# A change to a kernel

A Trainium2 kernel in Tile. Each change is traced through the code before it is run; then its result is given, and at the end why.

## The inputs

From the reference program:

~~~python
D_MODEL = 1024
BATCH = 1
SEQ = 256
DEPTH = 2
N_MIXERS = 2
N_SSM_LAYERS = (DEPTH + 1) // 2
N_ATT_LAYERS = DEPTH // 2
SSM_WIDTH = D_MODEL // 2
SSM_CH = 16
SSM_GROUPS = SSM_WIDTH // SSM_CH
SSM_STATE = 64
DT_MIN, DT_MAX = 1e-3, 1e-1
HEAD_DIM = 64
N_HEADS = D_MODEL // HEAD_DIM
N_KV_HEADS = N_HEADS // 4
KV_GROUP = N_HEADS // N_KV_HEADS
IDX_HEADS = max(4, D_MODEL // 128)
IDX_DIM = 64
TOPK_MAX = 256
Q_BLOCK = 128
ROPE_THETA = 10000.0
ATT_SPLITS = (N_HEADS * HEAD_DIM, N_KV_HEADS * HEAD_DIM, N_KV_HEADS * HEAD_DIM,
              IDX_HEADS * IDX_DIM, IDX_DIM, IDX_HEADS)
ATT_IN_COLS = sum(ATT_SPLITS)
D_FF = 4 * D_MODEL
NORM_EPS = 1e-6
DEPTH_2 = 1
SSD_EXPAND = 2
D_INNER = SSD_EXPAND * D_MODEL
SSD_HEAD_DIM = 64
SSD_HEADS = D_INNER // SSD_HEAD_DIM
SSD_GROUPS = 8
D_STATE = 128
SSD_CONV = 4
SSD_CHUNK = 128
SSD_CONV_DIM = D_INNER + 2 * SSD_GROUPS * D_STATE
SSD_NORM_GROUP = D_INNER // SSD_GROUPS
ATTN_WINDOWS = (128, 512, 2048)
ATTN_BLOCK = 128
def setup_inputs(seed=0):
    out = dict(first_inputs(seed))
    for name, value in second_inputs(seed + 1).items():
        if name != "x":
            out[name + "_2"] = value
    return out
def setup_inputs(seed=0):
    import zlib
    import numpy as np
    out = dict(_drawn_inputs(seed))
    spreads = {}
    factors = {'ssm_lam_re': 49.958,
     'norm1_g_2': 2.832,
     'ssd_conv_b_2': 8.0,
     'd_skip_2': 21.654,
     'ssd_norm_g_2': 4.318,
     'q_norm_g_2': 8.0,
     'k_norm_g_2': 8.0,
     'norm2_g_2': 3.214,
     'ffn_conv_b_2': 8.0}
    for name, (base, spread) in spreads.items():
        noise = np.random.default_rng([zlib.crc32(name.encode()), seed]).standard_normal(out[name].shape)
        drawn = base * np.exp(spread * noise) if base else spread * noise
        out[name] = __import__('jax').numpy.asarray(drawn.astype(out[name].dtype))
    for name, factor in factors.items():
        out[name] = (out[name] * factor).astype(out[name].dtype)
    return out
~~~

## The kernel

This version passes the check below. Parts that the changes do not touch are left out, as marked.

~~~python
import heapq
import math
from contextlib import ExitStack
import numpy as np
import concourse.bass as bass
import concourse.tile as tile
from concourse import mybir
from concourse._compat import with_exitstack
F32 = mybir.dt.float32
F32R = mybir.dt.float32r
I32 = mybir.dt.int32
BF16 = mybir.dt.bfloat16
AF = mybir.ActivationFunctionType
OP = mybir.AluOpType
AX = mybir.AxisListType
PSUM = bass.MemoryType.PSUM
T = 256
DM = 1024
KD = DM // 128
FF = 4096
WU = 1024
MAGIC = 12582912.0
NEG = -1e30
# ... lines 24 to 29 stand in the diff
MORE = 1
FF2 = 2816
NFT2 = FF2 // 128
@with_exitstack
def kernel_body(ctx: ExitStack, tc: tile.TileContext, d: dict, out: bass.AP, stages=None):
    nc = tc.nc
    act, dve, pe, pool = nc.scalar, nc.vector, nc.tensor, nc.gpsimd
    load, small = nc.sync.dma_start, nc.gpsimd.dma_start
    const = ctx.enter_context(tc.tile_pool(name="const", bufs=1))
    act_p = ctx.enter_context(tc.tile_pool(name="acts", bufs=1))
    nrm_p = ctx.enter_context(tc.tile_pool(name="nrm", bufs=2))
    sm_p = ctx.enter_context(tc.tile_pool(name="sm", bufs=4))
    raw_p = ctx.enter_context(tc.tile_pool(name="raw", bufs=4))
    w_p = ctx.enter_context(tc.tile_pool(name="w", bufs=8))
    ps_mm = ctx.enter_context(tc.tile_pool(name="ps_mm", bufs=4, space=PSUM))
    ps_acc = ctx.enter_context(tc.tile_pool(name="ps_acc", bufs=2, space=PSUM))
    ident = const.tile([128, 128], F32, name="ident")
    load(ident, d["c_ident"])
    x = act_p.tile([128, 2, DM], F32, name="x")
    def load_x():
        for h in range(2):
            load(x[:, h, :], d["x"][0, h * 128:(h + 1) * 128, :])
    mhalf = const.tile([128, 8], F32, name="mhalf")
    dve.memset(mhalf, -0.5)
    xTh = act_p.tile([128, 2, KD, 128], F32R, name="xTh")
    xTl = act_p.tile([128, 2, KD, 128], F32R, name="xTl")
    HS = (slice(0, 128), slice(128, 256))
    def mm_tile():
        return ps_mm.tile([128, 512], F32, tag="mm", name="mm")
    def acc_tile():
        return ps_acc.tile([128, 1024], F32, tag="acc", name="acc")
    clock = [0.0, 0]
    pend = []
# ... lines 63 to 69 left out
    def after(delay, fn):
        it = Later(clock[0] + delay, fn)
        clock[1] += 1
        heapq.heappush(pend, (it.due, clock[1], it))
        return it
# ... lines 75 to 78 left out
    def need(*items):
        for it in items:
            while it is not None and not it.done:
                due, _, nx = heapq.heappop(pend)
                clock[0] = max(clock[0], due)
                nx.run()
    def split(hi, lo, src):
        act.copy(hi, src)
# ... lines 87 to 90 left out
    stream = {"plan": [], "at": 0, "units": [], "sent": 0, "got": 0, "done": 0}
# ... lines 92 to 107 left out
        raw = raw_p.tile([128, WU], F32, tag="raw", name="raw")
        hi = wp.tile([128, WU], F32R, tag="wh", name="wh")
# ... lines 110 to 117 left out
    def planned(w, r0, nr, c0, ncol):
        per = WU // ncol
        for k in range(0, nr, per):
            m = min(per, nr - k)
            yield k, m, w[(r0 + k) * 128:(r0 + k + m) * 128, c0:c0 + ncol].rearrange("(k p) n -> p k n", p=128)
    def plan(w, r0, nr, c0, ncol):
        stage = stream["stage"]
        stream["plan"].append((id(w), r0, nr, c0, ncol))
        for k, m, src in planned(w, r0, nr, c0, ncol):
            stream["units"].append([src, None, None, stage, None])
    def block(w, r0, nr, c0, ncol):
        assert stream["plan"][stream["at"]] == (id(w), r0, nr, c0, ncol), (stream["plan"][stream["at"]], r0, nr, c0, ncol)
        stream["at"] += 1
        units = []
        per = WU // ncol
        for k in range(0, nr, per):
            m = min(per, nr - k)
            i = stream["got"]
            stream["got"] += 1
            while stream["sent"] <= i:
                send()
            wh, wl = stream["units"][i][1:3]
            units += [(k + j, wh[:, j, :], wl[:, j, :], j == m - 1) for j in range(m)]
        pump()
        return units
# ... lines 143 to 149 left out
    def tok_mms(dst, aTh, aTl, h, units, k0=0, first=True, last=True, final=None):
        n = units[0][1].shape[1]
        cuts = [(a, min(n, a + 512)) for a in range(0, n, 512)]
        for i, (k, wh, wl, end) in enumerate(units):
            for m, (lhs, rhs) in enumerate(((aTh, wh), (aTh, wl), (aTl, wh))):
                for a, b in cuts:
                    pe.matmul(dst[:, a:b], half(lhs, k0 + k, h), rhs[:, a:b],
                              start=first and i == 0 and m == 0, stop=last and i == len(units) - 1 and m == 2)
            if (h == 1) if final is None else final:
                consumed(end)
            tick(n * 0.00127)
    def feat_mms(dst, aTh, aTl, units, c0, final=False):
        for i, (k, wh, wl, end) in enumerate(units):
            for m, (lhs, rhs) in enumerate(((wh, aTh), (wh, aTl), (wl, aTh))):
                pe.matmul(dst.rearrange("p (h t) -> p h t", h=2), lhs[:, c0:c0 + 128], rhs[:, :, k, :],
# ... lines 165 to 168 left out
    def gain_rows(src):
        g = nrm_p.tile([128, DM], F32, tag="gain", name="gain", bufs=2)
        load(g, src.partition_broadcast(128))
        return g
    HALVES = (slice(0, 512), slice(512, 1024))
    squared = [None]
    def row_rstd(src):
        ss = sm_p.tile([128, 3], F32, tag="ss", name="ss")
        junk = nrm_p.tile([128, 512], BF16, tag="junk", name="junk", bufs=1)
        for i, cs in enumerate(HALVES):
            squared[0] = act.activation(junk, src[:, cs], AF.Square, accum_out=ss[:, i:i + 1])
# ... lines 180 to 184 left out
    def transposes(src, n=4):
        tp = mm_tile()
# ... lines 187 to 190 left out
    def to_T(hi, lo, src, h, nk, plain=None):
        for a in range(0, nk, 4):
            tv = transposes(src[:, a * 128:(a + 4) * 128]).rearrange("p (k t) -> p k t", t=128)
            if plain is not None:
                act.copy(plain[a // 4][:, :, HS[h]], tv)
            else:
                split(hi[:, h, a:a + 4, :], lo[:, h, a:a + 4, :], tv)
    def pre_norm(h, gain, delay, plain=None):
        r = row_rstd(x[:, h, :])
        xs = nrm_p.tile([128, DM], F32, tag="xs", name="xs")
        for cs in HALVES:
            dve.scalar_tensor_tensor(xs[:, cs], x[:, h, cs], r, gain[:, cs], OP.mult, OP.mult)
        xready[h] = after(delay, lambda: to_T(xTh, xTl, xs, h, KD, plain))
    xready = [None, None]
    def post_norm(h, acc, gain):
        r = row_rstd(acc)
        t = nrm_p.tile([128, DM], F32, tag="xs", name="pn_t")
        for cs in HALVES:
            dve.scalar_tensor_tensor(t[:, cs], acc[:, cs], r, gain[:, cs], OP.mult, OP.mult)
            dve.tensor_tensor(x[:, h, cs], x[:, h, cs], t[:, cs], OP.add)
    def add_x(h, acc, scale=None):
        for cs in HALVES:
            if scale is None:
                dve.tensor_tensor(x[:, h, cs], x[:, h, cs], acc[:, cs], OP.add)
            else:
                dve.scalar_tensor_tensor(x[:, h, cs], acc[:, cs], scale, x[:, h, cs], OP.mult, OP.add)
# ... lines 217 to 223 left out
    def mlp_plan(i):
        w1, w2 = W["mlp_w1"][i], W["mlp_w2"][i]
        for c in range(EARLY):
            plan(w1, 0, KD, c * 512, 512)
        for c in range(EARLY, NC):
            plan(w1, 0, KD, c * 512, 512)
            plan(w2, (c - EARLY) * 4, 4, 0, DM)
        plan(w2, (NC - EARLY) * 4, 4 * EARLY, 0, DM)
    def mlp(i, fin, hook):
        w1, w2 = W["mlp_w1"][i], W["mlp_w2"][i]
        acc = [acc_tile() for _ in range(2)]
        with tc.tile_pool(name=f"mlp{i}", bufs=2) as mp:
            def hid_tiles():
                return [mp.tile([128, 2, 4, 128], F32R, tag=t, name=t, bufs=3) for t in ("hh", "hl")]
            hid, hdl = {}, {}
            early = [block(w1, 0, KD, c * 512, 512) for c in range(EARLY)]
            for h in range(2):
                need(xready[h])
                for c in range(EARLY):
                    if h == 0:
                        hid[c] = hid_tiles()
                    ps = mm_tile()
                    tok_mms(ps, xTh, xTl, h, early[c])
                    r = relu2(mp, ps)
                    hdl[c, h] = after(2.0, lambda c=c, h=h, r=r: to_T(hid[c][0], hid[c][1], r, h, 4))
            for c in range(EARLY, NC):
                units = block(w1, 0, KD, c * 512, 512)
                hid[c] = hid_tiles()
                for b in range(0, 4, 2):
                    ps = mm_tile()
                    for e in range(2):
                        feat_mms(ps[:, e * T:(e + 1) * T], xTh, xTl, units, (b + e) * 128, b + e == 3)
# ... lines 256 to 258 left out
                units = block(w2, p * 4, 4, 0, DM)
                for h in range(2):
                    need(hdl.get((p, h)))
                    tok_mms(acc[h], *hid[p], h, units, 0, p == 0, False)
                if c == 4:
                    hook()
            units = block(w2, (NC - EARLY) * 4, 4 * EARLY, 0, DM)
            for h in range(2):
                for j in range(EARLY):
                    tok_mms(acc[h], *hid[NC - EARLY + j], h, [(k - 4 * j, a, b, e) for k, a, b, e in units[4 * j:4 * j + 4]],
                            0, False, j == EARLY - 1)
                fin(h, acc[h])
    def s5(hook):
        w_in, w_glu, w_out = d["ssm_w_in"][0], d["ssm_w_glu"][0], d["ssm_w_out"][0]
# ... lines 273 to 275 left out
        pp = st.enter_context(tc.tile_pool(name="s5", bufs=1, side="right"))
        rst = ExitStack()
        rp = rst.enter_context(tc.tile_pool(name="s5r", bufs=3, side="right"))
# ... lines 279 to 297 left out
        for c, nm in enumerate(("ssm_b_re", "ssm_b_im")):
            small(bnat[:, c], d[nm][0].rearrange("(s e) p c -> (e p) s c", e=2))
        cnat = wslot("wh").rearrange("p (c f e q) -> p c f e q", c=2, f=4, e=2)
        for c, nm in enumerate(("ssm_c_re", "ssm_c_im")):
# ... lines 302 to 305 left out
        for k in range(0, KD, 2):
            t = raw_p.tile([128, WU], F32, tag="raw", name="win")
            load(t.rearrange("p (k n) -> p k n", n=512),
                 w_in[k * 128:(k + 2) * 128, :].rearrange("(k p) n -> p k n", p=128))
# ... lines 310 to 316 left out
        tp = mm_tile()
# ... lines 318 to 325 left out
        need(*xready)
        def project(f):
            ps = mm_tile()
            for k in range(KD):
                pe.matmul(ps[:, :T], win[k][:, f * 128:(f + 1) * 128], xTf[k // 4][:, k % 4, :],
                          start=k == 0, stop=k == KD - 1)
            act.copy(u[:, f], ps[:, :T])
        def turn_C():
            for c in range(2):
                tp = mm_tile()
# ... lines 336 to 410 left out
        for c in range(2):
            tp = mm_tile()
# ... lines 413 to 415 left out
            act.copy(BT[:, c], tp.rearrange("p (f q) -> p f q", q=128))
# ... lines 417 to 420 left out
        def drive(i):
            bu = bus[i] = acc_tile().rearrange("p (e c t) -> p c e t", c=2, e=2)
# ... lines 423 to 461 left out
        def turn_in(i):
            bu, cs, sn = bus.pop(i), cosT[i], sinT[i]
            t1, t2, z1, z2, p3, p4 = prods[i] = [
                rp.tile([128, 2, T], F32, tag=f"r{n}", name=f"r{n}", bufs=2 if n in (2, 3) else 3) for n in range(6)]
            dve.tensor_tensor(t1, bu[:, 0], cs, OP.mult)
            dve.tensor_tensor(t2, bu[:, 1], sn, OP.mult)
            pool.tensor_tensor(t1, t1, t2, OP.add)
            dve.tensor_tensor(p3, bu[:, 1], cs, OP.mult)
            dve.tensor_tensor(p4, bu[:, 0], sn, OP.mult)
            pool.tensor_tensor(p3, p3, p4, OP.subtract)
        def turn_out(i):
            cs, sn = cosT[i], sinT[i]
# ... lines 474 to 478 left out
            dve.tensor_tensor(t1, z1, cs, OP.mult)
            dve.scalar_tensor_tensor(t2, z2, -1.0, sn, OP.mult, OP.mult)
            dve.tensor_tensor(p3, z1, sn, OP.mult)
            dve.tensor_tensor(p4, z2, cs, OP.mult)
            prods[i] = ((0, t1), (0, t2), (1, p3), (1, p4))
        def emit_y(i):
            f4 = i // 2
            if i % 2 == 0:
                yps[f4] = mm_tile()
            for e in range(2):
                s4, qs = rows(i, e)
                for n, (c, pr) in enumerate(prods[i]):
# ... lines 491 to 504 left out
        for i in range(8):
# ... lines 506 to 510 left out
            if i == 7:
                for g in (acc_tile(), acc_tile()):
                    gps += [g[:, cs] for cs in HALVES]
# ... lines 514 to 527 left out
        for h in range(2):
            acc = acc_tile()
            for k in range(4):
                for cs in HALVES:
                    pe.matmul(acc[:, cs], v[k][:, HS[h]], wo[k][:, cs], start=k == 0, stop=k == 3)
            tick(6.9)
            fin(h, acc)
        base_w["cap"] = 8
        st.close()
    def rope(dst, tmp, src, cos, sin, nh):
        cb = cos[:, None, :].to_broadcast([128, nh, 64])
        dve.tensor_tensor(dst, src, cb, OP.mult)
        for a, b in ((0, 32), (32, 0)):
            sb = sin[:, None, a:a + 32].to_broadcast([128, nh, 32])
            dve.tensor_tensor(tmp[:, :, a:a + 32], src[:, :, b:b + 32], sb, OP.mult)
        dve.tensor_tensor(dst, dst, tmp, OP.add)
    def heads(t):
        return t.rearrange("p (n e) -> p n e", e=64)
    def dsa_plan():
        w_in, w_out = W["att_w_in"][0], W["att_w_out"][0]
        for n in range(2):
            plan(w_in, 0, KD, 1536 + 292 * n, 292)
        for c0 in (1024, 0, 512):
            plan(w_in, 0, KD, c0, 512)
        plan(w_out, 0, KD, 0, DM)
    def dsa(hook):
        w_in, w_out = W["att_w_in"][0], W["att_w_out"][0]
        st = ExitStack()
        sp = st.enter_context(tc.tile_pool(name="dsa", bufs=1))
        rp = st.enter_context(tc.tile_pool(name="dsat", bufs=2))
        cosr = sp.tile([128, 2, 64], F32, name="cosr")
        sinr = sp.tile([128, 2, 64], F32, name="sinr")
        base = sp.tile([128, T], F32, name="base")
        load(cosr, d["c_cos"])
        load(sinr, d["c_sin"])
        load(base, d["c_base"])
        pj = sp.tile([128, 2, 584], F32, name="pj")
        wis = sp.tile([128, 2, 8], F32, name="wis")
# ... lines 566 to 569 left out
        kT = sp.tile([128, 4, T], F32, name="kT")
        qT = sp.tile([128, 2, 8, 128], F32, name="qT")
        NK = (128, 256)
        ti, tk, tq, tix = {}, {}, {}, {}
        def idx_T(h, io):
            iof = io.rearrange("p n e -> p (n e)")
            act.copy(qiT[:, h], transposes(iof[:, :512]).rearrange("p (j t) -> p j t", t=128))
            act.copy(kiT[:, HS[h]], transposes(iof[:, 512:640], 1)[:, :128])
            nk = NK[h]
            per = 512 // nk
            sco = rp.tile([128, T], F32, tag="sco", name="sco")[:, :nk]
            def scores(j0):
                need(*[ti[i] for i in range(h)])
                pss = [mm_tile().rearrange("p (j s) -> p j s", s=nk) for _ in range(2)]
                for j in range(j0, j0 + per):
                    for e in range(2):
                        es = slice(e * 64, e * 64 + 64)
                        pe.matmul(pss[e][:, j - j0, :], qiT[es, h, j, :], kiT[es, :nk], start=True, stop=True,
                                  tile_position=(e * 64, 0))
                clock[0] += per * 2 * nk * 0.0017
                rels = []
                for e in range(2):
                    rel = rp.tile([128, per, nk], F32, tag="PT", name="rel")
                    act.activation(rel, pss[e], AF.Relu)
                    rels.append(rel)
                for j in range(j0, j0 + per):
                    for e in range(2):
                        hd = 2 * j + e
                        w = wis[:, h, hd:hd + 1]
                        if hd == 0:
                            dve.tensor_scalar(sco, rels[e][:, j - j0], w, None, OP.mult)
                        else:
                            dve.scalar_tensor_tensor(sco, rels[e][:, j - j0], w, sco, OP.mult, OP.add)
            def topk(j0):
                scores(j0)
                bs = base[:, T - nk:]
                dve.scalar_tensor_tensor(sco, bs, 1e30, sco, OP.add, OP.add)
                m8 = rp.tile([128, 8], F32, tag="m8", name="m8")
                for _ in range(8):
                    dve.max(m8, sco)
                    dve.match_replace(sco, m8, sco, TAKEN)
                dve.tensor_scalar(sco, sco, TAKEN, 1e30, OP.is_equal, OP.mult)
                dve.tensor_tensor(bias[:, h, :nk], sco, bs, OP.add)
            if h == 0:
                tix[h] = after(1.5, lambda: topk(0))
            else:
                def first():
# ... lines 617 to 635 stand in the diff
                ps = mm_tile()
                tok_mms(ps, xTh, xTl, h, units)
                fn(h, ps)
        def on_kv(h, ps):
            act.copy(kv[:, h], ps)
            kr = rp.tile([128, 4, 2, 64], F32, tag="S", name="kr")
            kt = rp.tile([128, 4, 64], F32, tag="rt", name="kt", bufs=1)
            rope(kr[:, :, 0, :], kt, heads(kv[:, h, :256]), cosr[:, h], sinr[:, h], 4)
# ... lines 644 to 649 stand in the diff
                qt = rp.tile([128, 8, 64], F32, tag="rt", name="qt", bufs=1)
                rope(qr, qt, heads(ps), cosr[:, h], sinr[:, h], 8)
                tq[h, n] = after(3.6, lambda: act.copy(
                    qT[:, h, n * 4:n * 4 + 4],
                    transposes(qr.rearrange("p n e -> p (n e)")).rearrange("p (j t) -> p j t", t=128)))
            return fn
        oh, ol = xTh, xTl
        fins = {}
        def att(h, n):
            need(ti[h])
            while not tix[h].done:
                need(tix[h])
            need(tq[h, n // 2], *[tk[i] for i in range(h + 1)])
            nk = NK[h]
            aps = acc_tile().rearrange("p (e j s) -> p e j s", e=2, j=2)
            S = rp.tile([128, 4, T], F32, tag="S", name="S")[:, :, :nk]
            mx = rp.tile([128, 4], F32, tag="mx", name="mx")
            den = rp.tile([128, 4], F32, tag="den", name="den")
            for j in range(2):
                for e in range(2):
                    es = slice(e * 64, e * 64 + 64)
                    pe.matmul(aps[:, e, j, :nk], qT[es, h, 2 * n + j, :], kT[es, n, :nk], start=True, stop=True,
                              tile_position=(e * 64, 0))
            clock[0] += 4 * nk * 0.0017
            for j in range(2):
                for e in range(2):
                    i = 2 * j + e
                    dve.tensor_tensor_reduce(S[:, i], aps[:, e, j, :nk], bias[:, h, :nk], 1.0, -3e38,
                                             OP.add, OP.max, mx[:, i:i + 1])
            dve.tensor_scalar(mx, mx, -0.125, None, OP.mult)
            for i in range(4):
                act.activation(S[:, i], S[:, i], AF.Exp, scale=0.125, bias=mx[:, i:i + 1], accum_out=den[:, i:i + 1])
            dve.reciprocal(den, den)
            for i in range(4):
                dve.tensor_scalar(S[:, i], S[:, i], den[:, i:i + 1], None, OP.mult)
            def turn_P():
                PTs = []
                for s in range(nk // 128):
                    tp = mm_tile()
                    for i in range(4):
                        pe.transpose(tp[:, i * 128:(i + 1) * 128], S[:, i, s * 128:(s + 1) * 128], ident)
                    clock[0] += 0.44
                    PT = rp.tile([128, 2, 2, 128], F32, tag="PT", name="PT")
                    act.copy(PT, tp.rearrange("p (j e t) -> p j e t", j=2, e=2))
                    PTs.append(PT)
                def pv():
                    ops = mm_tile()
                    for s, PT in enumerate(PTs):
                        for e in range(2):
                            pe.matmul(ops[e * 64:e * 64 + 64, :256].rearrange("p (j t) -> p j t", j=2),
                                      kv[:, s, 256 + n * 64:256 + n * 64 + 64], PT[:, :, e, :],
                                      start=s == 0, stop=s == nk // 128 - 1, tile_position=(0, e * 64))
                    clock[0] += 0.5 * len(PTs)
                    split(oh[:, h, 2 * n:2 * n + 2, :], ol[:, h, 2 * n:2 * n + 2, :],
                          ops[:, :256].rearrange("p (j t) -> p j t", j=2))
                fins[h, n] = after(1.1, pv)
            fins[h, n] = after(3.2 + nk * 0.011, turn_P)
        def settle(h):
            for n in range(4):
# ... lines 709 to 715 stand in the diff
        for i, (h, n) in enumerate(((0, 0), (0, 1), (0, 2), (0, 3), (1, 0), (1, 1), (1, 2), (1, 3))):
            starts[h, n] = after((5.0, 9.0, 16.0, 19.0, 22.0, 27.0, 32.0, 37.0)[i], lambda h=h, n=n: att(h, n))
        tok_chunk(512, on_q(1))
        units = block(w_out, 0, KD, 0, DM)
        for h in range(2):
            settle(h)
            acc = acc_tile()
            tok_mms(acc, oh, ol, h, units)
            fin(h, acc)
        st.close()
    ZC, XC, DTC, QC, KC, VC, GSC, GAC = 0, 2048, 6144, 6176, 7712, 9248, 10784, 11808
    DENSE2 = (("z", 0), ("ga", 0), ("z", 1), ("ga", 1), ("z", 2), ("gs", 0), ("z", 3), ("gs", 1))
    COL2 = {"z": ZC, "ga": GAC, "gs": GSC}
    def mix2_plan():
        w_in, wsp, wap, wo = (W[n][0] for n in ("w_in_2", "w_ssd_proj_2", "w_attn_proj_2", "w_out_2"))
        for rd in range(2):
# ... lines 732 to 739 stand in the diff
        for nm, c in DENSE2:
            plan(w_in, 0, KD, COL2[nm] + c * 512, 512)
        for k0 in range(0, 16, 4):
            plan(wsp, k0, 4, 0, DM)
        plan(wo, 0, KD, 0, DM)
    def mix2(hook):
        w_in, wsp, wap, wo = (W[n][0] for n in ("w_in_2", "w_ssd_proj_2", "w_attn_proj_2", "w_out_2"))
        st = ExitStack()
        lp = st.enter_context(tc.tile_pool(name="m2l", bufs=1))
        dtcs = lp.tile([128, 2, 64], F32, name="dtcs")
        csT = lp.tile([32, 2, T], F32R, name="csT")
        dec = lp.tile([128, 32], F32, name="dec")
        cwb = lp.tile([128, 5, 32], F32, name="cwb")
        sng = lp.tile([128, 16], F32, name="sng")
        dsk = lp.tile([128, 16], F32, name="dsk")
        epsc = lp.tile([128, 1], F32, name="epsc")
        dve.memset(epsc, EPS)
        ga = lp.tile([128, 2, DM], F32, name="ga")
        xp = st.enter_context(tc.tile_pool(name="m2x", bufs=34))
        xbc = [xp.tile([128, T], F32, tag="f1k", name="xbc") for _ in range(32)]
        yst = ExitStack()
        yp = yst.enter_context(tc.tile_pool(name="m2y", bufs=1))
        yah = yp.tile([128, 2, 4, 128], F32R, name="yah")
        yal = yp.tile([128, 2, 4, 128], F32R, name="yal")
        def tok_chunk(c0, fn):
            units = block(w_in, 0, KD, c0, 512)
            for h in range(2):
                ps = mm_tile()
                tok_mms(ps, xTh, xTl, h, units)
                fn(h, ps)
        def feat_chunk(c0, fn):
            units = block(w_in, 0, KD, c0, 512)
            for b in range(0, 4, 2):
                ps = mm_tile().rearrange("p (b t) -> p b t", t=T)
                for e in range(2):
                    feat_mms(ps[:, e, :], xTh, xTl, units, (b + e) * 128, b + e == 3)
                fn(b, ps)
        def dt_part():
# ... lines 778 to 788 left out
            units = block(w_in, 0, KD, DTC, 128)
            ps = acc_tile()
            feat_mms(ps[:, :T], xTh, xTl, units, 0, True)
# ... lines 792 to 817 left out
            a, cs = v, m
# ... lines 819 to 821 left out
            for c in range(2):
                dve.tensor_tensor_scan(cs[:, HS[c]], one.to_broadcast([32, 128]), a[:, HS[c]], 0.0, OP.mult, OP.add)
            split(csT[:, 0], csT[:, 1], cs)
            dve.tensor_scalar(dt2[32:64], cs, -1.0, None, OP.mult)
            last = xbc[9][:32, :128]
            act.activation(last, cs[:, 0:128], AF.Exp, scale=-1.0, bias=cs[:, 127:128])
            def turn_dt():
                tp = mm_tile()
# ... lines 830 to 834 left out
            return after(25.0, turn_dt)
        def conv_chunk(c):
            def fn(b, ps):
                for e in range(2):
# ... lines 839 to 844 left out
                    th = cv_p.tile([128, T], F32, tag="th", name="th", bufs=1)
# ... lines 846 to 849 left out
        ap = ast.enter_context(tc.tile_pool(name="m2a", bufs=1))
        at_p = ast.enter_context(tc.tile_pool(name="m2at", bufs=2))
# ... lines 852 to 858 left out
        live = {}
        def attention(rd):
            qT, kT, v, fins = live[rd]
            psum = {}
            def item(h, hp, e):
# ... lines 864 to 866 left out
                sps = acc_tile()
                for g in range(3):
                    pe.matmul(sps[:, g * nh * 128:(g + 1) * nh * 128], qT[es, g * 2 + hp, HS[h]],
                              kT[es, g * 2 + hp, :nh * 128], start=True, stop=True, tile_position=(e * 64, 0))
                clock[0] += nb * 0.2
                P = at_p.tile([128, 768], F32, tag="P2", name="P2")[:, :nb * 128]
# ... lines 873 to 878 left out
                dve.reciprocal(mx[:, 1:2], mx[:, 1:2])
                dve.tensor_scalar(P, P, mx[:, 1:2], None, OP.mult)
                def turn_P():
                    PTs = []
                    for b0 in range(0, nb, 3):
                        tp = transposes(P[:, b0 * 128:(b0 + 3) * 128], 3)
                        PT = at_p.tile([128, 384], F32, tag="PT2", name="PT2")
                        act.copy(PT, tp[:, :384])
                        PTs.append(PT)
                    def pv():
                        if e == 0:
                            psum[h, hp] = mm_tile()
                        ops = psum[h, hp]
                        for b in range(nb):
                            g, s = divmod(b, nh)
                            c0 = (2 * hp + e) * 64
                            pe.matmul(ops[es, :128], v[:, s, g, c0:c0 + 64],
                                      PTs[b // 3][:, (b % 3) * 128:(b % 3 + 1) * 128],
                                      start=b == 0, stop=b == nb - 1, tile_position=(0, e * 64))
                        clock[0] += nb * 0.12
                        if e == 1:
                            split(yah[:, h, rd * 2 + hp, :], yal[:, h, rd * 2 + hp, :], ops[:, :128])
                    fins[h, hp, e] = after(1.0, pv)
                fins[h, hp, e] = after(2.6 + nb * 0.3, turn_P)
            for i in range(8):
                h, hp, e = i // 4, (i // 2) % 2, i % 2
                fins[h, hp, e] = after(1.0 + i * 5.0, lambda h=h, hp=hp, e=e: item(h, hp, e))
        def settle(fins):
            for k in list(fins):
                while not fins[k].done:
                    need(fins[k])
        for rd in range(2):
            qT = ap.tile([128, 6, T], F32, tag="qT2", name="qT2")
# ... lines 912 to 926 stand in the diff
                ss = at_p.tile([128, 8], F32, tag="qss", name="qss")
                act.activation(qs, pv, AF.Square)
                dve.tensor_reduce(ss, qs, AX.X, OP.add)
                rr = at_p.tile([128, 8], F32, tag="qrr", name="qrr")
                dve.tensor_scalar(ss, ss, 1.0 / 64, EPS, OP.mult, OP.add)
                pool.tensor_tensor(rr, ss, mhalf, OP.pow)
                dve.tensor_tensor(qs, pv, rr[:, :, None].to_broadcast([128, 8, 64]), OP.mult)
                def turn():
# ... lines 935 to 952 stand in the diff
            for c in range(4):
                conv_chunk(4 * (1 - rd) + c)
            if rd == 0:
                need(dtl)
                settle(live[0][3])
        settle(live[1][3])
        ast.close()
        units = block(wap, 0, 4, 0, DM)
        for h in range(2):
            acc = acc_tile()
            tok_mms(acc, yah, yal, h, units)
            act.copy(ga[:, h], acc)
        yst.close()
        hook()
        gp = st.enter_context(tc.tile_pool(name="m2g", bufs=1))
        gs = gp.tile([128, 2, DM], F32, name="gs")
        yh, yl = {}, {}
        sst = ExitStack()
        sp = sst.enter_context(tc.tile_pool(name="m2s", bufs=1))
        stp = sst.enter_context(tc.tile_pool(name="m2st", bufs=1))
        sel = sp.tile([32, 32], F32R, name="sel")
        act.copy(sel, ident[:32, :32])
        late = sp.tile([128, T], F32, name="late")
        load(late, d["c_late"])
        lateb = sp.tile([128, T], BF16, name="lateb")
        dve.tensor_copy(lateb, late)
        identb = sp.tile([128, 128], BF16, name="identb")
        dve.tensor_copy(identb, ident)
        ones = sp.tile([128, 1], F32, name="ones")
        dve.memset(ones, 1.0)
        zs, gl = {}, {}
        def group(g):
            BT, CT = xbc[16 + g], xbc[24 + g]
            R = acc_tile().rearrange("p (h c l) -> p h c l", h=4, c=2)
            RE = mm_tile().rearrange("p (h l) -> p h l", h=4)
# ... lines 988 to 999 left out
            tp = mm_tile()
# ... lines 1001 to 1003 left out
            cb = mm_tile()
# ... lines 1005 to 1013 left out
            act.copy(Bt, cb[:, 256:384])
# ... lines 1015 to 1017 left out
            for c in range(2):
# ... lines 1019 to 1022 left out
                Ms.append(M)
            def state():
                pps = mm_tile()
                pe.matmul(pps[:, :256], Bt, Xd.rearrange("p h q -> p (h q)"), start=True, stop=True)
                clock[0] += 0.45
                act.copy(prev, heads(pps[:, :256]))
                gl[g] = after(LAG_OUT, outputs)
            def outputs():
                if g not in zs:
                    gl[g] = after(1.0, outputs)
                    return
                yps = mm_tile().rearrange("p (f c l) -> p f c l", f=2, c=2)
# ... lines 1035 to 1053 left out
                gl[g] = after(LAG_SQ, lambda: sums(y, sq))
            def sums(y, sq):
                ps = mm_tile()
# ... lines 1057 to 1063 left out
                gl[g] = after(LAG_RS, lambda: norm(y, rs, ps))
# ... lines 1065 to 1074 left out
            gl[g] = after(LAG_ST, state)
        def gate(nm, c):
            def fn(h, ps):
                cs = HALVES[c]
                if nm == "gs":
                    act.activation(gs[:, h, cs], ps, AF.Tanh, scale=0.5)
                else:
                    t = stp.tile([128, 512], F32, tag="gt", name="gt")
                    act.activation(t, ps, AF.Tanh, scale=0.5)
                    dve.scalar_tensor_tensor(ga[:, h, cs], t, 1.0, ga[:, h, cs], OP.add, OP.mult)
            tok_chunk(COL2[nm] + c * 512, fn)
        def z_chunk(c):
            z = stp.tile([128, 4, T], F32, tag="z2", name="z2", bufs=2)
# ... lines 1088 to 1092 left out
        def wait_group(g):
            while not gl[g].done:
                need(gl[g])
        for g, (nm, c) in enumerate(DENSE2):
            if g:
                wait_group(g - 1)
            gl[g] = after(LAG_IN, lambda g=g: group(g))
# ... lines 1100 to 1103 left out
        need(gl[7])
        acc = [acc_tile() for _ in range(2)]
        merged = {}
        for k0 in range(0, 16, 4):
            units = block(wsp, k0, 4, 0, DM)
# ... lines 1109 to 1111 left out
            for h in range(2):
                tok_mms(acc[h], yh, yl, h, units, k0, k0 == 0, k0 == 12)
                if k0 == 12:
                    for cs in HALVES:
                        dve.scalar_tensor_tensor(gs[:, h, cs], gs[:, h, cs], 1.0, acc[h][:, cs], OP.add, OP.mult)
                        dve.tensor_tensor(gs[:, h, cs], gs[:, h, cs], ga[:, h, cs], OP.add)
                    merged[h] = after(3.0, lambda h=h: to_T(xTh, xTl, gs[:, h], h, KD))
        units = block(wo, 0, KD, 0, DM)
        for h in range(2):
            need(merged[h])
            acc = acc_tile()
            tok_mms(acc, xTh, xTl, h, units)
            fin(h, acc)
        st.close()
    NI = NFT2 // 2
    def ffn2_plan():
        wu, wd = W["w_up_2"][0], W["w_down_2"][0]
        for i in range(NI):
            for hf in range(2):
                plan(wu, 0, KD, hf * FF2 + i * 256, 256)
            if i >= EARLY:
                plan(wd, 2 * (i - EARLY), 2, 0, DM)
        plan(wd, 2 * (NI - EARLY), 2 * EARLY, 0, DM)
    def ffn2(hook):
        wu, wd = W["w_up_2"][0], W["w_down_2"][0]
        st = ExitStack()
        fp = st.enter_context(tc.tile_pool(name="ffn2", bufs=1))
        ft_p = st.enter_context(tc.tile_pool(name="ffn2t", bufs=2))
# ... lines 1140 to 1145 left out
        acc = [acc_tile() for _ in range(2)]
# ... lines 1147 to 1155 left out
        def gated(av):
            act.activation(av[0], av[0], AF.Silu)
            dve.tensor_tensor(av[0], av[0], av[1], OP.mult)
            hh = ft_p.tile([128, 2, 2, 128], F32R, tag="hh2", name="hh2", bufs=3)
            hl = ft_p.tile([128, 2, 2, 128], F32R, tag="hl2", name="hl2", bufs=3)
            split(hh, hl, av[0].rearrange("p b (h t) -> p h b t", h=2))
            return hh, hl
        early = [[block(wu, 0, KD, hf * FF2 + i * 256, 256) for hf in range(2)] for i in range(EARLY)]
        pre = [fp.tile([128, 4, T], F32, name=f"pre{i}") for i in range(EARLY)]
        tp = mm_tile()
# ... lines 1166 to 1169 left out
        for h in range(2):
            need(xready[h])
            for i in range(EARLY):
                ps = mm_tile()
                for hf in range(2):
                    tok_mms(ps[:, hf * 256:(hf + 1) * 256], xTh, xTl, h, early[i][hf])
                tk = ft_p.tile([128, 512], F32, tag="tk", name="tk")
                act.copy(tk, ps)
                def turn(h=h, i=i, tk=tk):
                    act.copy(pre[i][:, :, HS[h]], transposes(tk).rearrange("p (b t) -> p b t", t=128))
                    if h == 1:
                        hid[i] = gated([conv(hf, i, pre[i][:, 2 * hf:2 * hf + 2]) for hf in range(2)])
                hdl[i, h] = after(1.4, turn)
        def down(p):
            units = block(wd, 2 * p, 2, 0, DM)
            for h in range(2):
                tok_mms(acc[h], *hid[p], h, units, 0, p == 0, False)
        for i in range(EARLY, NI):
            av = []
            units = [block(wu, 0, KD, hf * FF2 + i * 256, 256) for hf in range(2)]
            for hf in range(2):
                ps = mm_tile().rearrange("p (b t) -> p b t", t=T)
                for e in range(2):
                    feat_mms(ps[:, e, :], xTh, xTl, units[hf], e * 128, e == 1)
                av.append(conv(hf, i, ps))
            hid[i] = gated(av)
            if i == EARLY:
                need(*hdl.values())
            down(i - EARLY)
        units = block(wd, 2 * (NI - EARLY), 2 * EARLY, 0, DM)
        for h in range(2):
            for j in range(EARLY):
                tok_mms(acc[h], *hid[NI - EARLY + j], h, [(k - 2 * j, a, b, e) for k, a, b, e in units[2 * j:2 * j + 2]],
                        0, False, j == EARLY - 1)
            fin(h, acc[h])
# ... lines 1205 to 1208 left out
    W = {n: [d[n][j] for j in range(d[n].shape[0])] for n in (
# ... lines 1210 to 1223 left out
    def fin(h, acc):
        name, nxt = now["name"], now["next"]
        with tc.high_priority(URGENT):
            if name in post_g:
                post_norm(h, acc, now["post"])
            else:
                add_x(h, acc, 0.5 if name == "mix2" else None)
# ... lines 1231 to 1245 left out
    def widen(w, name):
        if w["pool"] is None and w["cap"]:
            w["pool"] = wide.enter_context(tc.tile_pool(name=name, bufs=w["cap"]))
# ... lines 1249 to 1251 left out
    for i, name in enumerate(todo):
# ... lines 1253 to 1260 left out
def _constants():
# ... lines 1262 to 1274 left out
    for dil in (1, 4, 16):
        ok = (k <= q) & ((q - k) % dil == 0) & (q - k <= 128 * dil)
        blocks.append(np.where(ok, 0.0, NEG).reshape(128, 2, 128))
    c["c_mask2"] = np.stack(blocks, 1)
    return {n: np.ascontiguousarray(a, dtype=np.float32) for n, a in c.items()}
# ... lines 1280 to 1284 left out
def kernel(**inputs):
# ... lines 1286 to 1292 left out
    for name, a in data.items():
# ... lines 1294 to 1300 left out
~~~

## The check

Each version is built for the chip and then run in the instruction-level simulator with its race detector on. The run must end, and the outputs must be finite and agree with the reference within bounds. A version can fail by a data race, a semaphore race, a deadlock, NaN or inf, wrong values, a read of memory that it has not written, or a refusal by the build. The simulator fills memory that was never written with NaN and refuses most reads of bytes that still belong to an earlier tile. Tile gives a tile its slot at its first write; tiles of one tag take their slots in the order in which the code first writes them, while other ready work may be reordered; a deadlock over slots is found when the kernel is built. The race detector takes semaphore waits and drains, with what follows from them, as order. Queue order serves between TensorE's matmuls and transposes, except in the row-tile case below; on another engine it does not order a compute instruction's write after an earlier compute instruction's read, whatever the distance. It also counts as data races, when nothing orders them, two engines on one PSUM bank and 32-partition quadrant, reads included; two matmuls from different row tiles of one tiling mode into one bank and quadrant; and two Pool instructions in which different Q7 cores both read or both write the same 16 partitions, the cores being counted from each operand's start partition. A wait on an engine's compute instruction covers its earlier compute instructions. Most reads of SBUF or PSUM bytes last written under another tensor's name are refused, padding included.

## Change 1, to the kernel above

~~~diff
--- before.py
+++ after.py
@@ -24,6 +24,8 @@
 TAKEN = -3e38
 EPS = 1e-6
 URGENT = 1000
+LEAD = 4
+LEAD_LAG = (4.0, 4.0, 8.0, 10.0)
 DEFER = -100
 LAG_IN, LAG_ST, LAG_OUT, LAG_SQ, LAG_RS = 0.0, 2.2, 3.5, 3.2, 1.6
 QK_LAG = 10.0
@@ -617,19 +619,6 @@
                     scores(0)
                     tix[h] = after(2.0, lambda: topk(2))
                 tix[h] = after(1.5, first)
-        units = [block(w_in, 0, KD, 1536 + 292 * n, 292) for n in range(2)]
-        for h in range(2):
-            need(xready[h])
-            for n in range(2):
-                ps = mm_tile()
-                tok_mms(ps[:, :292], xTh, xTl, h, units[n])
-                act.copy(pj[:, h, 292 * n:292 * n + 292], ps[:, :292])
-            dve.tensor_scalar(wis[:, h], pj[:, h, 576:584], 8 ** -0.5 * 64 ** -0.5, None, OP.mult)
-            io = rp.tile([128, 10, 64], F32, tag="S", name="io")
-            it = rp.tile([128, 9, 64], F32, tag="rt", name="it", bufs=1)
-            rope(io[:, :9], it, heads(pj[:, h, :576]), cosr[:, h], sinr[:, h], 9)
-            act.copy(io[:, 9], io[:, 8])
-            ti[h] = after(4.5, lambda h=h, io=io: idx_T(h, io))
         def tok_chunk(c0, fn):
             units = block(w_in, 0, KD, c0, 512)
             for h in range(2):
@@ -644,6 +633,23 @@
             act.copy(kr[:, :, 1, :], kr[:, :, 0, :])
             tk[h] = after(3.0, lambda: act.copy(
                 kT[:, :, HS[h]], transposes(kr.rearrange("p n a e -> p (n a e)")).rearrange("p (j t) -> p j t", t=128)))
+        units = [block(w_in, 0, KD, 1536 + 292 * n, 292) for n in range(2)]
+        kv_units = block(w_in, 0, KD, 1024, 512)
+        for h in range(2):
+            need(xready[h])
+            for n in range(2):
+                ps = mm_tile()
+                tok_mms(ps[:, :292], xTh, xTl, h, units[n])
+                act.copy(pj[:, h, 292 * n:292 * n + 292], ps[:, :292])
+            dve.tensor_scalar(wis[:, h], pj[:, h, 576:584], 8 ** -0.5 * 64 ** -0.5, None, OP.mult)
+            io = rp.tile([128, 10, 64], F32, tag="S", name="io")
+            it = rp.tile([128, 9, 64], F32, tag="rt", name="it", bufs=1)
+            rope(io[:, :9], it, heads(pj[:, h, :576]), cosr[:, h], sinr[:, h], 9)
+            act.copy(io[:, 9], io[:, 8])
+            ti[h] = after(4.5, lambda h=h, io=io: idx_T(h, io))
+            ps = mm_tile()
+            tok_mms(ps, xTh, xTl, h, kv_units)
+            on_kv(h, ps)
         def on_q(n):
             def fn(h, ps):
                 qr = rp.tile([128, 8, 64], F32, tag="S", name="qr")
@@ -709,7 +715,6 @@
                 need(starts[h, n])
                 while not fins[h, n].done:
                     need(fins[h, n])
-        tok_chunk(1024, on_kv)
         tok_chunk(0, on_q(0))
         hook()
         starts = {}
@@ -732,8 +737,8 @@
             for i, c0 in enumerate((QC, KC, VC)):
                 for g in range(3):
                     plan(w_in, 0, KD, c0 + g * 512 + rd * 256, 256)
-                if rd == 0 and i == 0:
-                    plan(w_in, 0, KD, DTC, 128)
+                    if rd == 0 and 3 * i + g == LEAD - 1:
+                        plan(w_in, 0, KD, DTC, 128)
             for c in range(4):
                 plan(w_in, 0, KD, XC + (4 * (1 - rd) + c) * 512, 512)
         plan(wap, 0, 4, 0, DM)
@@ -912,15 +917,20 @@
             kT = ap.tile([128, 6, T], F32, tag="kT2", name="kT2")
             v = ap.tile([128, 2, 3, 256], F32, tag="v2", name="v2")
             turned = []
-            def proj(c0, gs, rd=rd):
-                units = {g: block(w_in, 0, KD, c0 + g * 512 + rd * 256, 256) for g in gs}
-                pss = {g: mm_tile().rearrange("p (h n) -> p h n", h=2) for g in gs}
+            def proj(*chunks, rd=rd):
+                units = [block(w_in, 0, KD, c0 + g * 512 + rd * 256, 256) for c0, g in chunks]
+                if len(chunks) > 2:
+                    acc = acc_tile()
+                    pss = [acc[:, cs] for cs in HALVES] + [mm_tile() for _ in chunks[2:]]
+                else:
+                    pss = [mm_tile() for _ in chunks]
+                pss = [ps.rearrange("p (h n) -> p h n", h=2) for ps in pss]
                 for h in range(2):
                     need(xready[h])
-                    for g in gs:
-                        tok_mms(pss[g][:, h], xTh, xTl, h, units[g])
+                    for ps, un in zip(pss, units):
+                        tok_mms(ps[:, h], xTh, xTl, h, un)
                 return pss
-            def qk(w, g, ps, qT=qT, kT=kT):
+            def qk(w, g, ps, lag, qT=qT, kT=kT):
                 pv = ps.rearrange("p h (n e) -> p (h n) e", e=64)
                 dst = (qT, kT)[w]
                 qs = at_p.tile([128, 8, 64], F32, tag="P2", name="qs")
@@ -935,18 +945,20 @@
                     tp = transposes(qs.rearrange("p n e -> p (n e)"))
                     act.activation(dst[:, g * 2:g * 2 + 2].rearrange("p j (h t) -> p h j t", h=2),
                                    tp.rearrange("p (h j t) -> p h j t", h=2, j=2), AF.Identity, scale=gq[:, w:w + 1])
-                turned.append(after(QK_LAG, turn))
-            if rd == 0:
-                for g, ps in proj(QC, (0, 1, 2)).items():
-                    qk(0, g, ps)
-                dtl = dt_part()
-            else:
-                for g in range(3):
-                    qk(0, g, proj(QC, (g,))[g])
-            for g in range(3):
-                qk(1, g, proj(KC, (g,))[g])
-            for g in range(3):
-                act.copy(v[:, :, g, :], proj(VC, (g,))[g])
+                turned.append(after(lag, turn))
+            chunks = [(QC, g) for g in range(3)] + [(KC, g) for g in range(3)] + [(VC, g) for g in range(3)]
+            for i in range(9):
+                w, g = divmod(i, 3)
+                if rd == 0 and i < LEAD:
+                    if i:
+                        continue
+                    for j, ps in enumerate(proj(*chunks[:LEAD])):
+                        qk(j // 3, j % 3, ps, LEAD_LAG[j])
+                    dtl = dt_part()
+                elif w < 2:
+                    qk(w, g, proj(chunks[i])[0], QK_LAG)
+                else:
+                    act.copy(v[:, :, g, :], proj(chunks[i])[0])
             need(*turned)
             live[rd] = (qT, kT, v, {})
             attention(rd)
~~~

### Trace

1. The diff, in order.
 - Constants: adds `LEAD = 4` and `LEAD_LAG` with four entries.
 - `dsa`, removal: the index projection loop moves down, below `on_kv`.
 - `dsa`, insertion: the loop now also takes `kv_units = block(w_in, 0, KD, 1024, 512)` and calls `on_kv(h, ps)` per half. Tags touched: `mm`, `S`, `rt`, and the weight slots `wh`/`wl`.
 - `dsa`, removal: `tok_chunk(1024, on_kv)` goes.
 - `mix2_plan`: the `DTC` plan moves from after Q2 to after K0.
 - `mix2.proj`: takes `(c0, g)` pairs; for more than two chunks it places the first two in one `acc` tile and the rest in `mm` tiles.
 - `qk`: gets a `lag`; the driver loop is rewritten over nine chunks.

2. Plan order against block order. In `dsa_plan` the order is two 292-column blocks, then 1024, 0, 512. The code calls block for the 292s, then 1024, then `tok_chunk(0, ...)`, then `tok_chunk(512, ...)`: equal. In `mix2_plan`, rd=0: with i=0, g=0..2 the test `3 * i + g == LEAD - 1` gives 0, 1, 2; at i=1, g=0 it gives 3, so DTC follows K0. The code blocks Q0, Q1, Q2, K0 in `proj(*chunks[:LEAD])`, then DTC in `dt_part`, then K1, K2, V0..V2. For rd=1 there is no DTC, and chunks go one by one. The assert in `block` holds throughout.

3. Names in the moved code. `on_kv` uses `kv`, `kT`, `cosr`, `sinr` and `tk`; `tk` and `kT` are created above, and `on_kv` is defined before the loop now. `ti[h]` binds `h` and `io` by default arguments; `tk`'s lambda closes over `on_kv`'s own `h` and `kr`. In `proj`, `chunks` is the parameter, and `proj(chunks[i])` passes one pair, so `c0, g` unpack. `divmod(i, 3)` gives i=0 → (0,0), i=4 → (1,1), i=8 → (2,2). For rd=0, i=1..3 are skipped, so all nine chunks are covered once. `qk(j // 3, j % 3, ...)` gives (0,0), (0,1), (0,2), (1,0): the right destinations, with gain column w.

4. Weight slots in `dsa`. A 292-column block has `per = 1024 // 292 = 3`, so units of 3, 3, 2: three units, six for both. The 512-column block has `per = 2`, four units. Ten units are now live across both halves, since `consumed` runs only for h=1. `w_p` has `bufs=8`. Question: do units 8 and 9 wait for ever? Whether a wide pool adds slots at this stage stands in left-out lines. Taking only eight, unit 8's first write waits for unit 0's release, whose last reader is the h=1 matmul of `units[0]`. The h=0 kv tile gets its first write from unit 6, which has a slot, so the `mm` first-write order is not blocked; only its k=4..7 matmuls wait. The h=1 matmuls of `units[0]` need `xTh` half 1 and an `mm` slot, and are other ready work. They free units 0 to 2, then 8 and 9 come in. No cycle follows from the printed lines, though the left-out `send` is not visible.

5. `mm` slots in that stretch. The order is h0n0, h0n1, h0kv, the two transposing tiles of half 1's `to_T`, the two `idx_T(0)` transposes (lag 4.5, within the 8 × 0.65 = 5.2 of h0kv's ticks), h1n0, the two score tiles, and so on. h0n0 and h0n1 free on their copies into `pj`; the `to_T` tiles free on `split`, the `idx_T(0)` transposes on copies to `qiT`/`kiT`; score tiles free on the Relu. Only h0kv can be held, one of four slots. Closed.

6. `S` (two slots) and `rt` (one). First writes run io0, kr0, io1, kr1. io1 needs io0's transposes, emitted by the due time 4.5 while kv's ticks run; kr1 needs kr0's, lag 3.0, while the 292 matmuls of h=1 tick 2 × 8 × 0.37 = 5.9. Each `rt` tile is released by `rope`'s last add. The transposes need only their source and an `mm` slot. `kiT` for half 0 reads only `[:128]`, and `scores` for half 1 needs `ti[0]`. The later `att` still needs `tk[i]`. Closed.

7. PSUM in the lead group. `acc_tile()` is [128, 1024] fp32, two banks; `HALVES` cuts it at 512, one bank each for Q0 and Q1. Q2 and K0 take two of four `mm` banks. Within a bank, half 0's group ends before half 1's `start=True`. The Trainium skill's PSUM page says `first_mm` clears bits over the bank, not data, so the finished half 0 stays. Q0 and Q1 lie in different banks, so ScalarE and VectorE reading one each do not collide; on one bank `tensor_tensor` overwrites `qs` after the Square and reduce, through `rr`. Shape: `[128, 512]` rearranged with h=2 gives 256 columns, as before.

8. Acc supply: the earlier stage's two `acc` tiles are released by its final updates. The lead takes the first slot, `dt_part`'s `acc_tile()` the second. By `need(xready[1])` between halves, half 1's `to_T` has emitted two transposing `mm` tiles; with Q2 and K0 held, two slots remain. Closed.

9. `P2` has two slots, and four `qs` tiles are asked for in the lead. qs2 waits for turn 0, qs3 for turn 1. Suspicion: does this knot with `mm`? Q2's bank is freed only after qs2 is written, K0's after qs3. Turns 0 and 1 share due time +4. If K1 enters first, the `mm` tiles are Q2, K0, K1, tp0: four slots. tp0 is available; it frees qs0, hence qs2, hence Q2's bank, and its own bank frees after the Identity. tp1 then has a bank, frees qs1, then qs3 and K0. qs4 (K1) needs turn 2 at +8; qs5 needs turn 3 at +10, emitted within K2. At most K1's bank is held then. Closed.

10. Lead weights: 256 columns give `per = 4`, two units a chunk, eight in all, which is exactly eight slots; DTC's one unit follows consumption in order, as h=1 walks the chunks in sequence. Closed.

11. Later uses. `need(*turned)` precedes `attention(rd)`; V copies wait on their own tiles; `dtl` is still set at i=0 of rd=0 and needed before rd=1, where `xbc[9]` would be overwritten by conv. Rd=1 projects one chunk at a time with `QK_LAG`, 5.2 per chunk against lag 10: qs2 waits for turn 0, whose transpose finds a free bank.

12. Weighing: no printed line gives a wrong value, an unordered access or an unwritten read. The riskiest point is ten live weight units against eight slots in `dsa`; the h=0 kv tile's first write from unit 6 and the independent h=1 matmuls break the circle. If it fails, a slot deadlock there comes first. The forecast is a pass.

Verdict before the run: it passes the check (chance of passing: 69 in 100).

### Result

The version passed the check.

## Why change 1 passed

A near version deadlocked:

~~~text
DeadlockException: Deadlock detected!
Tile qs_5681 (needed by I-5683, InstActivation from kernel.py::937) is waiting for a slot of tag 'P2' of pool 'm2at' (bufs=2); all of that tag's slots are held by qs_5665, qs_5673.
Tile mm_5863 (needed by I-5864, InstMatmult from kernel.py::189) is waiting for a slot of tag 'mm' (without tag= or offset=, a tile's tag is its name) of pool 'ps_mm' (bufs=4); all of that tag's slots are held by mm_5409, mm_5410, mm_5772, mm_5841.
[cut]
~~~

From that version to this one:

~~~diff
--- before.py
+++ after.py
@@ -26,4 +26,5 @@
 URGENT = 1000
 LEAD = 4
+LEAD_LAG = (4.0, 4.0, 8.0, 10.0)
 DEFER = -100
 LAG_IN, LAG_ST, LAG_OUT, LAG_SQ, LAG_RS = 0.0, 2.2, 3.5, 3.2, 1.6
@@ -930,5 +931,5 @@
                         tok_mms(ps[:, h], xTh, xTl, h, un)
                 return pss
-            def qk(w, g, ps, qT=qT, kT=kT):
+            def qk(w, g, ps, lag, qT=qT, kT=kT):
                 pv = ps.rearrange("p h (n e) -> p (h n) e", e=64)
                 dst = (qT, kT)[w]
@@ -945,5 +946,5 @@
                     act.activation(dst[:, g * 2:g * 2 + 2].rearrange("p j (h t) -> p h j t", h=2),
                                    tp.rearrange("p (h j t) -> p h j t", h=2, j=2), AF.Identity, scale=gq[:, w:w + 1])
-                turned.append(after(QK_LAG, turn))
+                turned.append(after(lag, turn))
             chunks = [(QC, g) for g in range(3)] + [(KC, g) for g in range(3)] + [(VC, g) for g in range(3)]
             for i in range(9):
@@ -953,8 +954,8 @@
                         continue
                     for j, ps in enumerate(proj(*chunks[:LEAD])):
-                        qk(j // 3, j % 3, ps)
+                        qk(j // 3, j % 3, ps, LEAD_LAG[j])
                     dtl = dt_part()
                 elif w < 2:
-                    qk(w, g, proj(chunks[i])[0])
+                    qk(w, g, proj(chunks[i])[0], QK_LAG)
                 else:
                     act.copy(v[:, :, g, :], proj(chunks[i])[0])
~~~

The weak place is the lead group in `proj(*chunks[:LEAD])`. It leaves Q2 and K0 in two of the four `mm` slots. Q2's slot is released only when `qs` number 2 has been computed. `P2` has two slots, held by `qs` 0 and 1 until their `turn` transposes, and each transpose needs an `mm` slot itself.

Slots go in the order of first writes. One later chunk ticks 2 × 8 × 0.325 = 5.2. With `LEAD_LAG` turns 0 and 1 fall due at +4.0, before K2's first write, which comes at least 5.2 later. So at most Q2, K0 and K1 stand ahead of the first transpose; it takes the fourth slot and frees `qs` 0, then `qs` 2, then Q2.

The near version used `QK_LAG = 10.0` for all four. Its message shows the circle: `qs_5681` waits for `P2` held by `qs_5665` and `qs_5673`, and `mm_5863`, likely turn 0's transpose, finds `mm_5409`, `mm_5410`, `mm_5772`, `mm_5841`, likely Q2, K0, K1 and K2. The `after(lag, turn)` and `LEAD_LAG[j]` lines are the difference. The deciding rule, slots by first-write order, comes from the check's text, and the message fits it. In the kernel before the change three `mm` tiles led, of which only Q2 stayed held; K2's first write came at least 2 × 5.2 = 10.4 later, after turn 0 at +10.0, so at most Q2, K0 and K1 stood ahead and one slot was left.

On a chip. No chip run of this version is shown, and a pass in the simulator leaves that open.

The trace in hindsight. The forecast was right. Step 9 decided it: it names `P2` with two slots, Q2 and K0 waiting on `qs` 2 and 3, and the order Q2, K0, K1, tp0 that the +4 lag gives.

Step 9, "At most K1's bank is held then", is false: during K2 its own bank is held as well, so up to two are taken and two remain for the transposes.

Step 4 rested on the left-out `send` and on whether a wider pool exists; the pass settles only that the ten units do not deadlock with the slots this stage has, not whether those are eight. Step 12 ranked that place as riskiest, while the near run broke at step 9's place. How much `dt_part` ticks is in left-out lines.

To carry over. When a change groups more projections before deferred transposes, count the accumulator slots first written before the first transpose, using the emission delay, and check that one slot remains for it while the source tag is full.
